# A change to a kernel

A Trainium2 kernel in Tile. Each change is traced through the code before it is run; then its result is given, and at the end why.

## The inputs

From the reference program:

~~~python
D_MODEL = 1024
BATCH = 1
SEQ = 1024
DEPTH = 1
ATT_HEAD_DIM = 64
D_ATT = D_MODEL // 2
N_ATT_HEADS = D_ATT // ATT_HEAD_DIM
D_CONV = D_MODEL // 2
N_CONV_GROUPS = 8
CONV_WIDTH = 31
Q_BLOCK = 128
LN_EPS = 1e-5
GATE_INIT_STD = 0.02
DEEPNORM_ALPHA = (2 * DEPTH) ** 0.25
DEEPNORM_BETA = (8 * DEPTH) ** -0.25
IN_WIDTHS = (D_ATT, D_ATT, D_ATT, D_ATT, D_CONV, D_CONV, D_CONV, D_MODEL, D_MODEL)
D_IN = sum(IN_WIDTHS)
_first_inputs = first_inputs
_narrow_inputs = first_inputs
DEPTH_2 = 2
NORM_EPS = 1e-5
N_EVEN = (DEPTH_2 + 1) // 2
N_ODD = DEPTH_2 // 2
POOL_WINDOWS = (2, 4, 8, 16)
N_POOL_GROUPS = len(POOL_WINDOWS)
POOL_WIDTH = D_MODEL
POOL_GC = POOL_WIDTH // N_POOL_GROUPS
CONV_WIDTH_2 = D_MODEL
CONV_K = 3
EVEN_WIDTH = POOL_WIDTH + CONV_WIDTH_2
EVEN_IN = POOL_WIDTH + 3 * CONV_WIDTH_2 + EVEN_WIDTH
HEAD_DIM = 64
N_HEADS = D_MODEL // HEAD_DIM
N_KV_HEADS = 2
GROUP = N_HEADS // N_KV_HEADS
ATTN_WIDTH = N_HEADS * HEAD_DIM
WINDOW = 128
CHUNK = 64
def setup_inputs(seed=0):
    out = dict(first_inputs(seed))
    for name, value in second_inputs(seed + 1).items():
        if name != "x":
            out[name + "_2"] = value
    for name, value in third_inputs(seed + 2).items():
        if name != "x":
            out[name + "_3"] = value
    return out
def setup_inputs(seed=0):
    import zlib
    import numpy as np
    out = dict(_drawn_inputs(seed))
    spreads = {}
    factors = {'b_out_odd_2': 8.0, 'conv_b_3': 2.735, 'ple_norm_w_3': 4.041}
    for name, (base, spread) in spreads.items():
        noise = np.random.default_rng([zlib.crc32(name.encode()), seed]).standard_normal(out[name].shape)
        drawn = base * np.exp(spread * noise) if base else spread * noise
        out[name] = __import__('jax').numpy.asarray(drawn.astype(out[name].dtype))
    for name, factor in factors.items():
        out[name] = (out[name] * factor).astype(out[name].dtype)
    return out
~~~

## The kernel

This version passes the check below. Parts that the changes do not touch are left out, as marked.

~~~python
import math
from contextlib import ExitStack, contextmanager
import numpy as np
import concourse.bass as bass
import concourse.tile as tile
from concourse import mybir
F32 = mybir.dt.float32
F32R = mybir.dt.float32r
BF16 = mybir.dt.bfloat16
I32 = mybir.dt.int32
AF = mybir.ActivationFunctionType
ALU = mybir.AluOpType
# ... lines 13 to 15 left out
S = 1024
D = 1024
HALF = 512
# ... lines 19 to 27 left out
def halves():
    return ((0, slice(0, HALF)), (1, slice(HALF, S)))
def half(h):
    return slice(h * HALF, (h + 1) * HALF)
# ... lines 32 to 51 left out
class Core:
    def __init__(self, ctx, tc, I):
        self.tc, self.nc, self.I = tc, tc.nc, I
        nc = self.nc
        self.cp = ctx.enter_context(tc.tile_pool(name="consts", bufs=1))
        self.wp = ctx.enter_context(tc.tile_pool(name="weights", bufs=3))
        self.pp = ctx.enter_context(tc.tile_pool(name="psum", bufs=4, space=PSUM))
# ... lines 59 to 64 left out
    def constants(self):
        nc = self.nc
        self.ident = self.const("ident", (128, 128))
        self.ones = self.cp.tile([128, 128], F32, name="ones")
        nc.gpsimd.memset(self.ones, 1.0)
        self.identb = self.cp.tile([128, 128], BF16, name="identb")
        nc.gpsimd.tensor_copy(self.identb, self.ident)
    def n(self, base):
        self.uid += 1
        return f"{base}_{self.uid}"
    @contextmanager
    def pool(self, name, bufs=1, side=None):
# ... lines 77 to 80 left out
    def const(self, name, shape, dt=F32, pool=None):
        t = (pool or self.cp).tile(list(shape), dt, name=name)
        self.nc.sync.dma_start(t, self.I[name])
        return t
    def mm_bank(self):
        return self.pp.tile([128, HALF], F32, tag="mm", name=self.n("mm"), bufs=3)
    def aux_bank(self):
        return self.pp.tile([128, HALF], F32, tag="aux", name=self.n("aux"), bufs=2)
# ... lines 89 to 102 left out
        ps = self.mm_bank()
        for i in range(n):
            nc.tensor.matmul(ps[:, 0:128], a, a, start=i == 0, stop=i == n - 1)
    def split_into(self, src, hi, lo, eng=None):
        self.nc.scalar.copy(hi, src)
        (eng or self.nc.gpsimd).tensor_sub(lo, src, hi.bitcast(F32))
    def mm3(self, ps, w, x, half, first=True, last=True, cols=slice(None)):
        hi, lo = w
        n, total = 0, 3 * x.n
        for k in range(x.n):
            xh, xl = x.at(k, half)
            for a, b in ((hi, xh), (hi, xl), (lo, xh)):
                ins = self.nc.tensor.matmul(ps, a[:, k, :], b[:, cols], start=first and n == 0, stop=last and n == total - 1).ins
                if self.pin is not None:
                    self.after(ins, self.pin)
                    self.pin = None
                n += 1
            if self.hooks and k in (x.n // 2 - 1, x.n - 1):
                self.mark = ins
# ... lines 122 to 124 left out
    def dense(self, srcs, x, evac, group=1):
        self.dense_list([(src, lambda hf, ps, i=i: evac(i, hf, ps)) for i, src in enumerate(srcs)], x, group)
    def dense_list(self, items, x, group=1):
        load = lambda its: [self.weight(src, x.n, 128) for src, _ in its]
        for g in range(0, len(items), group):
# ... lines 130 to 136 left out
            for h in range(2):
                for w, (_, evac) in zip(loaded, its):
                    self.one(w, x, h, evac)
    def dense_half(self, srcs, x, evac, h, cols=slice(0, HALF), eng=None):
        for i, src in enumerate(srcs):
            self.one(self.weight(src, x.n, 128, eng), x, h, lambda hf, ps, i=i: evac(i, ps), cols)
    def one(self, w, x, h, evac, cols=slice(0, HALF)):
        ps = self.mm_bank()[:, 0:cols.stop - cols.start]
        self.mm3(ps, w, x, h, cols=cols)
        evac(h, ps)
        self.tick()
    def tick(self):
        for _ in range(min(self.rate, len(self.bg))):
# ... lines 150 to 153 left out
    def tables(self, name):
        pre = self.nc.scalar.preload_act_table_set(name).ins
        for i in self.users:
            self.after(pre, i)
        self.pre, self.users = pre, []
    def after(self, ins, first):
        self.tc.add_manual_dep(ins, first.name, mybir.DependencyInfo(mybir.DependencyClass.NoSync, mybir.DependencyReason.DATA), reason="tables")
    def act(self, out, in_, func, **kw):
        ins = self.nc.scalar.activation(out, in_, func, **kw).ins
        if self.pre is not None:
            self.after(ins, self.pre)
        self.users.append(ins)
    def in_turn(self, ins):
        if self.mark is not None:
            self.after(ins.ins, self.mark)
            self.turned = ins.ins
    def rsqrt(self, pool, v, n):
# ... lines 171 to 177 left out
        for _ in range(3):
            a, z = t(), t()
            nc.vector.scalar_tensor_tensor(a, y, -0.5, y, op0=ALU.mult, op1=ALU.mult)
            nc.vector.tensor_mul(a, a, v)
            nc.vector.scalar_tensor_tensor(z, a, 1.5, y, op0=ALU.add, op1=ALU.mult)
            y = z
        return y
    def exp(self, pool, x):
        nc, shape = self.nc, list(x.shape)
        n, t = (pool.tile(shape, F32, name=self.n("exp")) for _ in range(2))
        b = pool.tile(shape, I32, name=self.n("expb"))
        ts = nc.vector.tensor_scalar
        ts(n, x, 1.0 / math.log(2.0), 1000.0, op0=ALU.mult, op1=ALU.min)
        ts(n, n, -1000.0, ROUND, op0=ALU.max, op1=ALU.add)
        nc.vector.tensor_scalar_add(n, n, -ROUND)
        for c in LN2:
            nc.vector.scalar_tensor_tensor(x, n, -c, x, op0=ALU.mult, op1=ALU.add)
        ts(x, x, 1.0, -1.0, op0=ALU.min, op1=ALU.max)
        self.act(t, x, AF.Tanh, scale=0.5)
        ts(x, t, -1.0, 1.0, op0=ALU.mult, op1=ALU.add)
        nc.vector.reciprocal(x, x)
        nc.vector.scalar_tensor_tensor(x, t, 1.0, x, op0=ALU.add, op1=ALU.mult)
# ... lines 200 to 205 stand in the diff
    def stat_bank(self):
        self.turn = (self.turn + 1) % len(self.stat_tags)
        tag = self.stat_tags[self.turn]
        return self.aux_bank() if tag == "aux" else self.pp.tile([128, HALF], F32, tag="stat", name=self.n("stat"), bufs=1)
    def col_sums(self, ps, at, accs, n=4):
        for b in range(n):
            for i, acc in enumerate(accs):
                self.in_turn(self.nc.tensor.matmul(ps[:, at + b:at + b + 1], acc[:, b * 128:(b + 1) * 128], self.ones[:, 0:1],
                                                   start=i == 0, stop=i == len(accs) - 1))
    def spread(self, pool, col, tag, n=4, bufs=2):
        ps = self.stat_bank()
        for b in range(n):
            self.in_turn(self.nc.tensor.matmul(ps[:, b * 128:(b + 1) * 128], col[:, b:b + 1].to_broadcast([128, 128]),
                                               self.ident, start=True, stop=True))
        row = pool.tile([128, n * 128], F32, tag=tag, name=self.n(tag), bufs=bufs)
        self.nc.scalar.copy(row, ps[:, :n * 128])
        return row
    def inverse_rms(self, pool, accs, eps, dim, n=4):
        ps = self.stat_bank()
        self.col_sums(ps, 0, accs, n)
        v = pool.tile([128, n], F32, tag=f"rmsv{n}", name=self.n("rmsv"), bufs=2)
        self.nc.vector.tensor_scalar(v, ps[:, 0:n], 1.0 / dim, eps, op0=ALU.mult, op1=ALU.add)
        return self.rsqrt(pool, v, n)
class Squares:
    def __init__(self, K, pool, n=HALF, tag="sq", bufs=2, key=0, engines=None):
        self.engines = engines or (K.nc.vector, K.nc.gpsimd)
        self.K, self.pool, self.n, self.tag, self.bufs, self.key, self.accs, self.count = K, pool, n, tag, bufs, key, [], 0
    def add(self, src, scale=1.0):
        K, nc = self.K, self.K.nc
        T = lambda tag, bufs: self.pool.tile([128, self.n], F32, tag=tag, name=K.n(tag), bufs=bufs)
        i = self.count % 2
        if self.count < 2:
            self.accs.append(T(f"{self.tag}{self.key}{i}", 1))
            nc.scalar.activation(self.accs[i], src, AF.Square, scale=scale)
        else:
            sq = T(self.tag, self.bufs)
# ... lines 242 to 248 left out
    def __init__(self, K, tmp, y, gcol, eps, keys=(0, 1)):
        self.K, self.tmp, self.y, self.gcol, self.eps, self.keys = K, tmp, y, gcol, eps, keys
# ... lines 251 to 258 left out
        K = self.K
        self.row[hf] = K.spread(K.ypools[0], K.inverse_rms(self.tmp, self.acc[hf].total(), self.eps, D), "row")
def block1(K, hold, g0, then):
# ... lines 262 to 265 left out
    K.spill = {}
    K.tables("sigmoid_and_others")
    es1, ex = ExitStack(), ExitStack()
    p1, px = left(es1, "p1"), right(ex, "px")
    x = Act(K, 8, "x", (px, px))
    bin_ = p1.tile([128, 44], F32, name="b_in")
    with K.pool("pr") as pr:
        K.warm(37)
        K.first = [K.weight_tiles(8, 128) for _ in range(2)]
        def weight(i, ks):
            raw, hi, lo = (t[:, ks] for t in K.first[i])
            nc.sync.dma_start(raw, w_in[(20, 16)[i]][:, ks])
            K.split_into(raw, hi, lo, nc.vector)
        def put(ks, hf):
            for k in ks:
                raw = pr.tile([128, HALF], F32, name=f"xraw{k}{hf}")
                nc.sync.dma_start(raw, I["xT"][k][:, half(hf)])
                x.put(k, hf, raw, nc.vector)
        a, b = slice(0, 4), slice(4, 8)
        weight(0, a)
        put([0], 0)
        weight(1, a)
        put([1, 2, 3], 0)
        weight(0, b)
        weight(1, b)
        put(range(4, 8), 0)
# ... lines 292 to 301 stand in the diff
        K.stat_tags = "stat",
        cz, az = attention1(K, pb, bin_, x, v, mask)
    es1.close()
    K.stat_tags = "stat", "aux"
    el = ExitStack()
    if True:
        pl = left(el, "pl")
        lng, lnb = K.const("ln_g", (128, 8), pool=pl), K.const("ln_b", (128, 8), pool=pl)
        with ExitStack() as em:
            pm = left(em, "pm")
            m = Act(K, 8, "m", (pm, pm))
            with K.pool("pz") as pz:
                merge(K, pm, pz, m, cz, az)
            ex.close()
            hp = right(hold, "h")
            h = [hp.tile([128, S], F32, name=f"h{e}") for e in range(8)]
            K.ypools = [right(hold, "ya"), None]
            n0 = Norm(K, pl, K.activation(), g0, 1e-5, keys=(0, 0))
            ln = [LayerNorm(K, pl, D, 1e-5, bufs=4, engines=e) for e in (None, (nc.vector, nc.vector))]
            w_out = [I["w_out"][e] for e in range(8)]
            cross = {}
# ... lines 323 to 348 left out
            def finish(hf, engines=None):
                t = [a[:, half(hf)] for a in h]
                sg, rows = Squares(K, pl, bufs=4, key="g", engines=engines), []
# ... lines 352 to 354 left out
                def factors():
# ... lines 356 to 359 left out
                    T = lambda: pl.tile([128, 4], F32, tag="rmsv", name=K.n("rmsv"), bufs=5)
                    v, q, u = T(), T(), T()
# ... lines 362 to 367 left out
                    rows.extend([r, K.rsqrt(pl, u, 4)])
                def scale():
                    r = K.spread(pl, rows[0], "lnrow", bufs=1)
# ... lines 371 to 375 left out
                def row():
                    n0.row[hf] = K.spread(K.ypools[0], rows[1], "row")
# ... lines 378 to 383 left out
        K.ypools[1] = right(hold, "yb")
        center, factors, scale, row = finish(1, (nc.vector, nc.vector))
        K.hooks, K.pinned = [center] + wait(5) + [factors] + wait(1) + [scale] + wait(2) + [row], True
        more = then(h, n0)
        K.pinned = False
        el.close()
    return h, n0, more
class LayerNorm:
    def __init__(self, K, pool, dim, eps, n=HALF, bufs=2, engines=None):
        self.engines = engines
        self.K, self.pool, self.dim, self.eps, self.n, self.bufs, self.count = K, pool, dim, eps, n, bufs, 0
    def add(self, t, eng=None):
        K, nc = self.K, self.K.nc
# ... lines 397 to 405 left out
    def center(self, t, more=None):
        K, nc = self.K, self.K.nc
        row = K.stat_bank()[:, :self.n]
        K.in_turn(nc.tensor.matmul(row, K.ones, self.s, start=True, stop=True))
        self.sq = Squares(K, self.pool, self.n, "sq", self.bufs, engines=self.engines)
        for e, a in enumerate(t):
# ... lines 412 to 419 left out
def spilled(K, name, j, hs, t):
    if (name, j) not in K.spill:
        K.spill[name, j] = K.dp.tile([128, S], F32, name=K.n("sp_" + name))
    K.nc.sync.dma_start(K.spill[name, j][:, hs], t)
def projections(K, pa, bin_, x, v):
    nc, I = K.nc, K.I
    w_in = I["w_in"]
    cw = K.const("conv_w", (128, 4, 31), pool=pa)
    cb = K.const("conv_b", (128, 4), pool=pa)
    bv = K.const("b_v", (128, 512), pool=pa)
    items = []
    def conv_tile(j):
        sb = pa.tile([128, S], F32, tag="sig", name=K.n("sig"), bufs=3)
        cpad = pa.tile([128, 30 + S], F32, tag="cpad", name=K.n("cpad"), bufs=4)
        nc.gpsimd.memset(cpad[:, :30], 0.0)
        o = pa.tile([128, S], F32, tag="co", name=K.n("co"), bufs=2)
        def evb(hf, ps):
            K.act(sb[:, half(hf)], ps, AF.Sigmoid, bias=bin_[:, 20 + j:21 + j])
        def eva(hf, ps):
            nc.vector.scalar_tensor_tensor(cpad[:, 30 + hf * HALF:30 + (hf + 1) * HALF], ps, bin_[:, 16 + j:17 + j],
                                           sb[:, half(hf)], op0=ALU.add, op1=ALU.mult)
            if hf == 1:
                K.bg.append(first)
                K.bg.extend(lambda tap=tap: tapped(tap) for tap in range(29, -1, -1))
                K.bg.append(lambda: spilled(K, "conv", j, slice(0, S), o))
        def first():
            nc.vector.tensor_scalar(o, cpad[:, 30:30 + S], cw[:, j, 30:31], cb[:, j:j + 1], op0=ALU.mult, op1=ALU.add)
        def tapped(tap):
            nc.vector.scalar_tensor_tensor(o, cpad[:, tap:tap + S], cw[:, j, tap:tap + 1], o, op0=ALU.mult, op1=ALU.add)
        items.append((w_in[20 + j], evb))
        items.append((w_in[16 + j], eva))
    K.rate = 4
    for j in range(4):
        conv_tile(j)
    for hf in range(2):
        ps = [K.mm_bank() for _ in range(2)]
        for k in range(8):
            for (_, wh, wl), p in zip(K.first, ps):
                xh, xl = x.at(k, hf)
                for n, (a, b) in enumerate(((wh, xh), (wh, xl), (wl, xh))):
                    nc.tensor.matmul(p, a[:, k, :], b, start=k + n == 0, stop=k + n == 9)
        for p, (_, evac) in zip(ps, items):
            evac(hf, p)
    K.dense_list(items[2:], x)
    for c in range(2):
        wa, wb = K.weight(I["w_v"][c, 0], 4, 256), K.weight(I["w_v"][c, 1], 4, 256)
        for tb in range(8):
            ps = K.mm_bank()
            n = 0
            for k in range(8):
                wh, wl = (wa, wb)[k // 4]
                xh, xl = x.at(k, tb // 4)
                ts = slice(tb % 4 * 128, (tb % 4 + 1) * 128)
                for a, b in ((xh, wh), (xl, wh), (xh, wl)):
                    nc.tensor.matmul(ps[:, :256], a[:, ts], b[:, k % 4, :], start=n == 0, stop=n == 23)
                    n += 1
            nc.vector.tensor_add(v[:, tb, c * 256:(c + 1) * 256], ps[:, :256], bv[:, c * 256:(c + 1) * 256])
            K.tick()
    def gate(name, col):
        def ev(i, hf, ps):
            t = pa.tile([128, HALF], F32, tag="gt", name=K.n("gt"), bufs=3)
            g = pa.tile([128, HALF], F32, tag="gs", name=K.n("gs"), bufs=2)
# ... lines 482 to 489 left out
def conv_branch(K, pb):
    nc = K.nc
    lg, lb = K.const("conv_ln_g", (128, 4), pool=pb), K.const("conv_ln_b", (128, 4), pool=pb)
    Q = 256
    T = lambda tag, bufs: pb.tile([128, Q], F32, tag=tag, name=K.n(tag), bufs=bufs)
    def stretch(q):
        hs, ln, t = slice(q * Q, (q + 1) * Q), LayerNorm(K, pb, 512, 1e-5, Q, 1), []
        def load():
            for j in range(4):
                t.append(T("lnt", 4))
# ... lines 500 to 504 left out
        def gated(j):
# ... lines 506 to 508 left out
            z, g = T("sq", 1), T("lnsum", 1)
# ... lines 510 to 518 left out
    return [s for q in range(S // Q) for s in stretch(q)]
def attention1(K, pb, bin_, x, v, mask):
    nc, I = K.nc, K.I
    w_in = I["w_in"]
    b8 = pb.tile([128, 4], F32, name="b8")
    nc.vector.tensor_scalar_mul(b8, bin_[:, 0:4], 0.125)
    qk = {}
    def project(name, p):
        hi = pb.tile([128, S], F32R, tag=name + "h", name=K.n(name + "h"), bufs=2)
        lo = pb.tile([128, S], F32R, tag=name + "l", name=K.n(name + "l"), bufs=2)
        qk[name, p] = (hi, lo)
        def ev(_, hf, ps):
            hs = half(hf)
            f = pb.tile([128, HALF], F32, tag="qkf", name=K.n("qkf"), bufs=2)
# ... lines 533 to 538 left out
    def gate(i):
        def ev(_, hf, ps):
            t = pb.tile([128, HALF], F32, tag="gt", name=K.n("gt"), bufs=1)
# ... lines 542 to 546 left out
    K.bg += conv_branch(K, pb)
    late = []
    K.rate = 2
    for p in range(4):
# ... lines 551 to 554 left out
        (qh, ql), (kh, kl) = qk["q", p], qk["k", p]
        for n in range(8):
            tb = n if p < 3 else 7 - n
            with K.tc.high_priority(offset=2000):
                o = attention_step(K, pb, p, tb, qh, ql, kh, kl, v, mask, o if n % 4 else None)
                if n % 4 == 3:
                    hs = half(tb // 4)
                    zt = pb.tile([128, HALF], F32, tag="zt", name=K.n("zt"), bufs=1)
# ... lines 563 to 566 left out
                    else:
                        late.append((tb // 4, zt))
# ... lines 569 to 571 left out
    def gated(c):
        a = Act(K, 4, None, None)
        a.t = {(j, hf): x.t[2 * j + hf, c] for j in range(4) for hf in range(2)}
        return a
    def load(a, name, j, tag):
        t = pb.tile([128, S], F32, tag=tag, name=K.n("ld"), bufs=4)
        nc.sync.dma_start(t, K.spill[name, j])
        for hf in (1, 0):
            a.put(j, hf, t[:, half(hf)], nc.vector)
    cz, az = gated(0), gated(1)
    for j in range(4):
        load(cz, "cz", j, "e")
    for j in range(3):
        load(az, "az", j, "z")
    for hf, t in late:
        az.put(3, hf, t, nc.vector)
    return cz, az
def attention_step(K, pb, p, tb, qh, ql, kh, kl, v, mask, o):
    nc = K.nc
    L = (tb + 1) * 128
# ... lines 592 to 612 stand in the diff
        nc.vector.tensor_tensor(e[:, :L], e[:, :L], z[:, :L], op=ALU.max)
        nc.vector.tensor_tensor_scan(e[:, rev], e[:, rev], e[:, rev], 0.0, op0=ALU.add, op1=ALU.bypass)
        nc.vector.tensor_sub(z[:, :L], z[:, :L], e[:, :L])
        K.act(z[:, :L], z[:, :L], AF.Exp)
        wt = pb.tile([128, 8, 128], F32, tag="wt", name=K.n("wt"), bufs=3)
        for s0 in range(0, tb + 1, 4):
            ns = min(4, tb + 1 - s0)
            pt = K.tp_bank()
            for i in range(ns):
                nc.tensor.transpose(pt[:, i * 128:(i + 1) * 128], z[:, (s0 + i) * 128:(s0 + i + 1) * 128], K.ident)
            src = pt[:, :ns * 128].rearrange("p (a b) -> p a b", b=128)
            if hh == 0:
                nc.scalar.copy(wt[:, s0:s0 + ns, :], src)
            else:
                nc.vector.tensor_copy(wt[:, s0:s0 + ns, :], src)
        wts.append(wt)
    if o is None:
        o = K.mm_bank()
    oc = slice((tb % 4) * 128, (tb % 4) * 128 + 128)
    for sb in range(tb + 1):
        for hh in range(2):
            hd = 2 * p + hh
            nc.tensor.matmul(o[hh * 64:hh * 64 + 64, oc], v[:, sb, hd * 64:hd * 64 + 64], wts[hh][:, sb, :],
                             start=sb == 0, stop=sb == tb)
    return o
def merge(K, pm, pz, m, cz, az):
    nc, I = K.nc, K.I
    K.tables("sigmoid_and_others")
    b2 = K.const("b_conv_proj", (128, 8), pool=pm)
# ... lines 642 to 645 left out
        ps = {}
# ... lines 647 to 663 left out
def even(K, h, norm, pe):
# ... lines 665 to 667 left out
    cw = K.const("conv_w_2", (128, 8, 3), pool=pe)
    psc = K.const("pool_scale_2", (128, 8), pool=pe)
    ic = K.const("pool_count", (128, 4, 16), pool=pe)
    row2, sz, wp, up = {}, {}, {}, {}
    def silu_z(j):
        def ev(hf, ps):
            if hf == 0 and j not in sz:
                sz[j] = pe.tile([128, S], F32, tag="sz", name=K.n("sz"), bufs=2)
# ... lines 676 to 686 left out
    def padded():
        t = pe.tile([128, 16 + S], F32, tag="up", name=K.n("up"), bufs=3)
# ... lines 689 to 696 left out
    def pooled_group(g, pg, m):
        w = 2 << g
        pl = []
        for i in range(2):
# ... lines 701 to 704 left out
            while sh < w:
                n = padded()
                nc.vector.tensor_add(n[:, 16:], s[:, 16:], s[:, 16 - sh:16 + S - sh])
# ... lines 708 to 713 left out
            hi = pg.tile([128, S], F32R, tag="plh", name=K.n("plh"), bufs=2)
            lo = pg.tile([128, S], F32R, tag="pll", name=K.n("pll"), bufs=2)
# ... lines 716 to 735 left out
    def conv_tile(j, m):
        cu = pe.tile([128, 16 + S], F32, tag="up", name=K.n("cu"), bufs=3)
        t = pe.tile([128, 16 + S], F32, tag="up", name=K.n("cv"), bufs=3)
        nc.gpsimd.memset(cu[:, 14:16], 0.0)
        def evc(_, hf, ps):
            nc.vector.tensor_mul(t[:, half(hf)], ps, row2[hf])
        def evh(_, hf, ps):
# ... lines 743 to 748 left out
        def evb(_, hf, ps):
# ... lines 750 to 763 left out
    sz[2] = third.enter_context(K.pool("pt", side="right")).tile([128, S], F32, name="sz2")
# ... lines 765 to 791 left out
def rope_tables(K, pool):
    nc, I = K.nc, K.I
    cs = pool.tile([128, S], F32, name="rope_c")
    sn = pool.tile([128, S], F32, name="rope_s")
    f = K.const("rope_freq", (128, 2), pool=pool)
    pi = pool.tile([128, S], I32, name="rope_i")
    nc.sync.dma_start(pi, I["positions_2"].to_broadcast([128, S]))
# ... lines 799 to 808 left out
    K.act(cs, cs, AF.Sin, scale=0.5)
# ... lines 810 to 812 left out
class Odd:
    def __init__(self, K, h, norm, po, pq, rope):
        nc = K.nc
        self.K, self.h, self.norm, self.po, self.pq, self.rope = K, h, norm, po, pq, rope
        self.bo = K.const("b_in_odd_2", (128, 18), pool=po)
        self.sink = K.const("attn_sinks_2", (128, 8, 2), pool=po)
# ... lines 819 to 821 left out
        self.mask = po.tile([128, 4, 256], BF16, name="swmask")
        m32 = K.const("sw_mask", (128, 256), pool=pq)
        for i in range(4):
            nc.vector.tensor_copy(self.mask[:, i, :], m32)
        nc.vector.memset(self.mask[:, 0, 0:128], NEG)
# ... lines 827 to 830 left out
        self.K.nc.scalar.activation(f, f, AF.Identity, scale=scale, bias=b)
        return f
    def gate(self, j):
        K, nc = self.K, self.K.nc
        def ev(hf, ps):
            if hf == 0:
                self.z[j] = self.po.tile([128, S], F32, tag="z", name=K.n("z"), bufs=2)
# ... lines 838 to 844 left out
    def rotated(self, col, scale, b, tag, bufs, out, key):
        K, nc = self.K, self.K.nc
        swap = [i ^ 8 if i < 16 else i for i in range(32)]
        cs, sn = self.rope
        def ev(hf, ps):
            hs = half(hf)
            if hf == 0:
                out[key] = tuple(self.po.tile([128, S], F32R, tag=tag + c, name=K.n(tag + c), bufs=bufs) for c in "hl")
# ... lines 853 to 856 left out
            nc.vector.tensor_mul(f, f, cs[:, hs])
            nc.vector.tensor_add(f, f, sw)
            K.split_into(f, out[key][0][:, hs], out[key][1][:, hs])
        return K.I["w_in_odd_2"][col], ev
    def query(self, j):
        return self.rotated(j, 0.125, self.b8[:, j:j + 1], "q", 2, self.q, j)
    def values(self):
        K, nc = self.K, self.K.nc
        self.v = self.po.tile([128, 8, 128], F32, name="v_t")
        def ev(hf, ps):
            f = self.linear(ps, hf, 1.0, self.bo[:, 9:10])
            pt = K.tp_bank()
            for i in range(4):
                nc.tensor.transpose(pt[:, i * 128:(i + 1) * 128], f[:, i * 128:(i + 1) * 128], K.ident)
            nc.scalar.copy(self.v[:, 4 * hf:4 * hf + 4, :], pt.rearrange("p (a b) -> p a b", b=128))
        return K.I["w_in_odd_2"][9], ev
    def inputs(self):
        keys = self.rotated(8, 1.0, self.bo[:, 8:9], "k", 1, self.q, "k")
        self.K.dense_list([keys, self.values(), self.query(0), self.gate(0)], self.norm.y, group=4)
    def step(self, j, t0, o):
# ... lines 877 to 894 stand in the diff
            nc.vector.tensor_tensor(m[:, 0:2], m[:, 0:2], sk, op=ALU.max)
            nc.vector.tensor_scalar_mul(m[:, 2:4], m[:, 0:2], -1.0)
            nc.vector.tensor_sub(m[:, 4:6], sk, m[:, 0:2])
            K.act(m[:, 4:6], m[:, 4:6], AF.Exp)
            p = po.tile([128, 2, 256], F32, tag="p", name=K.n("p"), bufs=3)
            for i in range(2):
                K.act(p[:, i, :], sc[:, i, :], AF.Exp, bias=m[:, 2 + i:3 + i], accum_out=m[:, 6 + i:7 + i])
            nc.vector.tensor_add(m[:, 6:8], m[:, 6:8], m[:, 4:6])
            nc.vector.reciprocal(m[:, 6:8], m[:, 6:8])
            for i in range(2):
                nc.vector.tensor_scalar_mul(p[:, i, :], p[:, i, :], m[:, 6 + i:7 + i])
            pt = K.tp_bank()
            for i in range(2):
                for b in range(2):
                    if t0 + i + b > 0:
                        c = (2 * i + b) * 128
                        nc.tensor.transpose(pt[:, c:c + 128], p[:, i, b * 128:(b + 1) * 128], K.ident)
            w = po.tile([128, 4, 128], F32, tag="pt", name=K.n("pt"), bufs=4)
            c = 1 if t0 == 0 else 0
            src = pt[:, c * 128:].rearrange("p (a b) -> p a b", b=128)
            if hh:
                nc.scalar.copy(w[:, c:, :], src)
# ... lines 917 to 919 left out
        for i in range(2):
            tb = t0 + i
            bs = [b for b in range(2) if tb - 1 + b >= 0]
            for b in bs:
                for hh in range(2):
                    nc.tensor.matmul(o[hh * 64:hh * 64 + 64, tb % 4 * 128:(tb % 4 + 1) * 128],
                                     self.v[:, tb - 1 + b, hh * 64:hh * 64 + 64], ws[hh][:, 2 * i + b, :], start=b == bs[0], stop=b == 1)
    def pair(self, j, beside):
        K, nc = self.K, self.K.nc
        self.om[j] = K.dp.tile([128, S], F32, name=K.n("sp_om"))
        for tb in range(0, 8, 2):
            with K.tc.high_priority(offset=2000):
                if tb % 4 == 0:
                    o = K.mm_bank()
                self.step(j, tb, o)
            if tb // 2 in beside:
                beside[tb // 2]()
            if tb % 4 == 2:
                with K.tc.high_priority(offset=2000):
                    z = self.z[j][:, half(tb // 4)]
                    nc.vector.tensor_mul(z, o, z)
                    nc.sync.dma_start(self.om[j][:, half(tb // 4)], z)
def odd(K, h, norm, gf, g3):
    nc, I = K.nc, K.I
    y = norm.y
    with K.pool("po") as po:
# ... lines 946 to 958 left out
        with K.pool("tn2") as tn:
            n2 = Norm2(K, tn, None, gf, g3, 1e-5, 1e-6)
            bo = K.const("b_out_odd_2", (128, 8), pool=tn)
# ... lines 962 to 971 left out
            def out(hf, es):
                K.dense_half([w[e] for e in es], m, lambda i, ps: ev(es[i], hf, ps), hf)
# ... lines 974 to 989 left out
class Norm2(Norm):
# ... lines 991 to 993 left out
        super().__init__(K, tmp, y, g12, eps1, keys=(0, 0))
# ... lines 995 to 1002 left out
    def finish(self, hf, h):
        K, nc, tmp = self.K, self.K.nc, self.tmp
        ps = K.stat_bank()
# ... lines 1006 to 1022 left out
        else:
            for step in self.store(h, hf, tmp, r1):
                step()
    def store(self, h, hf, pool, r1):
        K, nc = self.K, self.K.nc
        row1 = K.spread(pool, r1, "row1", bufs=1)
        def step(k):
            if hf == 0:
                self.x[k] = K.dp.tile([128, S], F32, name=K.n("sp_x"))
# ... lines 1032 to 1034 left out
        return [lambda k=k: step(k) for k in range(8)]
# ... lines 1036 to 1048 left out
SB = 2
class S5:
    def __init__(self, K):
        self.K = K
        dram = lambda name, shape: K.dp.tile(list(shape), F32, name=name)
        self.uD, self.yD, self.kD = dram("s5uD", (8, 128, S)), dram("s5yD", (64, 16, 8, 128)), dram("s5kD", (64, 16, 256))
        self.gD, self.hD = dram("s5gD", (8, 128, 4, 2, 128)), dram("s5hD", (8, 128, 4, 2, 128))
        self.tD = dram("s5tD", (2, 128, 2, 2, 32))
    def matrices(self, pool):
        K, nc = self.K, self.K.nc
# ... lines 1059 to 1064 left out
        steps = [clear]
        for hb in range(2):
            steps += self.powers(pool, hb)
            for sb in range(16 // SB):
                steps += self.batch(pool, hb, sb)
        return steps
    def powers(self, pool, hb):
        K, nc, I = self.K, self.K.nc, self.K.I
        P, V = 16, nc.vector
        pairs = slice(hb * P, (hb + 1) * P)
# ... lines 1075 to 1082 left out
        def begin():
            tp = t["pool"] = tmp.enter_context(K.pool("s5t"))
            steps = K.const("s5_steps", (128, 8), pool=tp).unsqueeze(1).to_broadcast(sh)
            dt = load(tp, "log_dt", (128, P))
            K.exp(tp, dt)
            for src, dst in (("a_re", "re"), ("a_im", "im")):
# ... lines 1089 to 1091 left out
                V.tensor_tensor(part(tp, dst + "8", sh), y.unsqueeze(2).to_broadcast(sh), steps, op=ALU.mult)
# ... lines 1093 to 1110 left out
        def power():
# ... lines 1112 to 1123 left out
            for n, (r, i) in enumerate(((r8, i8), (r16, i16))):
                T = part(tp, f"turn{n}", (128, 2, 2, P))
                for k in range(2):
                    V.tensor_copy(T[:, k, k], r)
                V.tensor_copy(T[:, 0, 1], i)
                V.tensor_scalar_mul(T[:, 1, 0], i, -1.0)
                for k in range(2):
                    nc.sync.dma_start(self.tD[n][:, k, :, pairs], T[:, k])
# ... lines 1132 to 1149 left out
        def fetch(*names):
            r = [pool.tile([128, P, 16], F32, tag=f"s5in{i}", name=K.n("s5in"), bufs=1) for i in range(2)]
            for x, n in zip(r, names):
# ... lines 1153 to 1167 left out
    def cmul(self, pool, out_r, out_i, x, p, neg):
        (xr, xi), (pr, pi), eng = x, p, self.K.nc.gpsimd
        T = lambda: pool.tile([128, SB, 9, 16], F32, tag="cmul", name=self.K.n("cmul"), bufs=1)[:, :, :out_r.shape[2], :]
        t = T()
# ... lines 1172 to 1174 left out
        t = T()
# ... lines 1176 to 1181 left out
    def batch(self, pool, hb, sb):
        K, nc = self.K, self.K.nc
        ps_, p0 = slice(sb * SB, (sb + 1) * SB), hb * 16 + sb * SB
        at = (p0 // 4, slice(None), slice(p0 % 4, p0 % 4 + SB))
# ... lines 1186 to 1188 left out
        def inject():
# ... lines 1190 to 1197 left out
            nc.scalar.copy(gt, pt.rearrange("p (a c b) -> p a c b", c=2, b=128))
# ... lines 1199 to 1204 left out
        def taps():
            bd = pool.tile([128, SB, 2, 32], F32, tag="s5bd", name=K.n("s5bd"), bufs=1)
            nc.gpsimd.memset(bd, 0.0)
            for par in range(2):
                r = slice(par * 64, par * 64 + 64)
                for c in range(2):
                    nc.gpsimd.tensor_copy(bd[r, :, c, par * 16:par * 16 + 16], self.b[c][r, ps_, :])
            kt = K.aux_bank()
# ... lines 1213 to 1217 left out
            nc.scalar.copy(ks, kt[0:SB * 32, 0:128])
            nc.sync.dma_start(self.kz[p0 * 32:(p0 + SB) * 32, 128:256], ks)
        return [inject, outputs, taps]
    def inject(self, X, U, pool, bt):
        K, nc = self.K, self.K.nc
        g = pool.tile([128, 4, 2, 128], F32, tag="s5g", name=K.n("s5g"), bufs=2)
        nc.sync.dma_start(g, self.gD[bt])
        for c in range(2):
            x = K.score_bank()
# ... lines 1227 to 1231 left out
            if c:
                nc.scalar.copy(dst, src)
# ... lines 1234 to 1236 left out
    def carry(self, X, bt, c0):
        nc, ps_ = self.K.nc, slice(bt * 4, bt * 4 + 4)
        n = (126 - c0) // 2 + 1
        sh = (128, 2, 4, n)
        for s in range(2):
            t = self.tmp.tile([128, HALF], F32, tag="th", name=self.K.n("s5ca"), bufs=2)
            t = t[:, 0:8 * n].rearrange("p (a b c) -> p a b c", a=2, b=4)
            x = X[:, s, ps_, c0 - 1:126:2].unsqueeze(1).to_broadcast(sh)
            f = self.turn[:, s, :, ps_].unsqueeze(3).to_broadcast(sh)
            nc.vector.tensor_tensor(t, x, f, op=ALU.mult)
            o = X[:, :, ps_, c0:127:2]
            nc.vector.tensor_add(o, o, t)
    def recur(self, X, pool):
        nc, sh = self.K.nc, (128, 2, 2, 32)
        def step(c):
# ... lines 1252 to 1255 left out
        return [lambda c=c: step(c) for c in range(3, 127, 2)]
    def outputs(self, X, U, pool, bt):
        K, nc = self.K, self.K.nc
# ... lines 1259 to 1261 left out
        L = pool.tile([128, 8, 128], F32, tag="s5L", name=K.n("s5L"), bufs=2)
        for j in range(8):
            src = self.kD[bt * 8:bt * 8 + 8, :, 128 - 16 * j:256 - 16 * j].rearrange("g h c -> h g c")
            (nc.sync, nc.scalar)[j % 2].dma_start(L[j * 16:j * 16 + 16], src)
        Y = pool.tile([128, 8, 128], F32, tag="s5Y", name=K.n("s5Y"), bufs=2)
        ys = [K.score_bank(), K.score_bank()]
        at = lambda par, i, c0: ys[par][:, i * 128 + c0:(i + 1) * 128]
        for i in range(4):
            for par in range(2):
                nc.tensor.matmul(at(par, i, 0), L[:, 2 * i + par, :], U(8 * bt + 2 * i + par), start=i == 0, stop=False)
        for i in range(4):
            for c in range(2):
                for par in range(2):
                    r = slice(par * 64, par * 64 + 64)
                    nc.tensor.matmul(at(par, i, 1), h[r, i, c, :], X[r, c, bt * 4 + i, 0:127], start=False, stop=i == 3 and c == 1)
        for par in range(2):
            dst = Y.rearrange("p (a b) c -> p a b c", b=2)[:, :, par, :]
            src = ys[par].rearrange("p (a b) -> p a b", b=128)
            if par:
                nc.scalar.copy(dst, src)
# ... lines 1282 to 1286 left out
class SSD:
    def __init__(self, K, norm, store, pd, pc):
        self.K, self.norm, self.store, self.pd, self.pc = K, norm, store, pd, pc
        self.mixd, self.groups = {}, {}
    def constants(self):
        K, nc, pd = self.K, self.K.nc, self.pd
        self.tri, self.after = K.const("tri", (128, 128), pool=pd), K.const("after", (128, 128), pool=pd)
        self.after1 = pd.tile([128, 128], F32R, name="after1")
        nc.scalar.copy(self.after1, self.after)
        self.cw, self.cb = K.const("conv_w_3", (128, 16, 4), pool=pd), K.const("conv_b_3", (128, 16), pool=pd)
        nc.gpsimd.tensor_scalar_mul(self.cw, self.cw, 0.5)
        nc.gpsimd.tensor_scalar_mul(self.cb, self.cb, 0.5)
        self.Dh, self.nw = K.const("ssd_D_3", (128, 16), pool=pd), K.const("ssd_norm_w_3", (128, 8), pool=pd)
# ... lines 1300 to 1302 left out
    def times(self, tp):
        K, nc, I, pool = self.K, self.K.nc, self.K.I, self.pd
# ... lines 1305 to 1310 left out
        b, al = K.const("dt_bias_3", (128, 16), pool=tp), K.const("A_log_3", (128, 16), pool=tp)
        bc = lambda x: x.unsqueeze(1).to_broadcast((128, 8, 16))
        x, e, s, q, p = (tp.tile(sh, F32, name=K.n("sp")) for _ in range(5))
# ... lines 1314 to 1318 left out
        def steps():
# ... lines 1320 to 1340 left out
        def decays():
            r = []
            for name, m in (("ecs", self.tri), ("dec", self.after), ("tot", K.ones)):
                ps = K.aux_bank()
# ... lines 1345 to 1349 left out
        return [lambda: product(0), lambda: product(1), steps, lambda: None, lambda: None, decays]
    def conv_in(self, g, i):
        K, nc, pool, cw = self.K, self.K.nc, self.pc, self.cw
# ... lines 1353 to 1355 left out
        def ev(_, hf, ps):
# ... lines 1357 to 1371 left out
    def to_time(self, src, dst, at):
        K, nc = self.K, self.K.nc
        for b in range(2):
# ... lines 1375 to 1380 left out
            if b:
                nc.scalar.copy(o, i)
            else:
                nc.vector.tensor_copy(o, i)
    def rest(self, g, pool):
        K, nc, y = self.K, self.K.nc, self.norm.y
        sz = pool.tile([128, 8, 256], F32, tag="szt", name=K.n("szt"), bufs=2)
        wz = [K.weight(K.I["w_z_3"][g, i], 4, 256) for i in range(2)]
        for tb in range(8):
            ps = K.mm_bank()
            n = 0
            for k in range(8):
                wh, wl = wz[k // 4]
                xh, xl = y.at(k, tb // 4)
                ts = slice(tb % 4 * 128, (tb % 4 + 1) * 128)
                for p, q in ((xh, wh), (xl, wh), (xh, wl)):
                    nc.tensor.matmul(ps[:, :256], p[:, ts], q[:, k % 4, :], start=n == 0, stop=n == 23)
                    n += 1
            z = sz[:, tb, :]
            nc.scalar.activation(z, ps[:, :256], AF.Copy, scale=self.zc[:, tb:tb + 1])
# ... lines 1401 to 1415 left out
    def scan(self, g, pool):
        K, nc = self.K, self.K.nc
        t, xt, bt, sz = self.groups[g]
        CT, BT = t[3], t[2]
        hs = slice(4 * g, 4 * g + 4)
# ... lines 1421 to 1424 left out
        for c in range(8):
            cs = slice(c * 128, (c + 1) * 128)
            ps = K.aux_bank()
            for n, a in enumerate(self.ap):
# ... lines 1429 to 1453 left out
            if c < 7:
                xw = pool.tile([128, 256], F32, tag="xw", name=K.n("xw"), bufs=2)
                nc.gpsimd.tensor_tensor(v64(xw), v64(x), h64(self.dec[:, c, hs]), op=ALU.mult)
                pn = K.aux_bank()
# ... lines 1458 to 1480 left out
        K, sz = self.K, self.groups[g][3]
# ... lines 1482 to 1485 left out
    def leave(self, g, b, i, pool):
        K, nc, e = self.K, self.K.nc, 2 * g + i
        if b == 0:
            self.mixd[e] = K.dp.tile([128, S], F32, name=K.n("sp_mb"))
# ... lines 1490 to 1496 left out
def block3(K, h, norm, s5, out):
# ... lines 1498 to 1502 left out
    dram = lambda name: K.dp.tile([128, S], F32, name=K.n(name))
    zsd, ygd, mad = [{e: dram(n) for e in range(8)} for n in ("sp_zs", "sp_yg", "sp_ma")]
    U = lambda g: h[g // 8][:, g % 8 * 128:(g % 8 + 1) * 128]
    with K.pool("sd") as pd, K.pool("sc") as pc:
# ... lines 1507 to 1518 left out
        with K.pool("s5") as ps5:
# ... lines 1520 to 1554 left out
            with K.pool("s5z") as pz, K.pool("sdt") as tp:
# ... lines 1556 to 1559 left out
                z = lambda es, hf: K.dense_half([win[8 + e] for e in es], y, lambda i, ps: evz(es[i], hf, ps), hf)
# ... lines 1561 to 1569 left out
        with K.pool("ssd") as p:
            ssd.rest(0, p)
            Dc = K.const("s5_D_3", (128, 8), pool=pd)
# ... lines 1573 to 1598 left out
    last(K, h, norm, ssd.mixd, mb, mad, out)
def glu(K, ssd, p, pc, store, ygd, zsd, mad):
    nc, I = K.nc, K.I
    bg = K.const("s5_b_glu_3", (128, 8), pool=K.cp)
# ... lines 1603 to 1618 left out
        K.act(t, ps, AF.Tanh, scale=0.5, bias=bg[:, e:e + 1])
# ... lines 1620 to 1624 left out
    for hf in range(2):
        K.dense_half([I["w_glu_3"][e] for e in range(8)], yg, lambda e, ps: ev(e, hf, ps), hf)
        if hf == 0:
            for e, t in enumerate(early):
                nc.sync.dma_start(t, ssd.mixd[e][:, half(0)])
            K.bg += [lambda e=e, t=t: mb.put(e, 0, t, nc.vector) for e, t in enumerate(early)]
# ... lines 1631 to 1635 left out
def last(K, h, norm, mixd, mb, mad, out):
    nc, I = K.nc, K.I
    gp, gf = K.const("ple_norm_w_3", (128, 8), pool=K.cp), K.const("final_norm_w_3", (128, 8), pool=K.cp)
    K.tables("sigmoid_and_others")
    with K.pool("la") as pl:
        for e in range(8):
            nc.sync.dma_start(h[e], norm.x[e])
        T = lambda n, bufs: pl.tile([128, HALF], F32, tag=n, name=K.n(n), bufs=bufs)
        pa = Act(K, 2, "pa", (pl, pl))
        def load(src, put):
            t = T("ld", 4)
# ... lines 1647 to 1659 left out
        for hf in range(2):
# ... lines 1661 to 1666 left out
            for k in range(2):
                load(I["pT_3"][k][:, half(hf)], lambda t: pa.put(k, hf, t, nc.vector))
        acc, wp = {}, {}
        def ple(e, hf, ps):
            t = T("pg", 2)
# ... lines 1672 to 1678 left out
            K.mm3(pp, (wh[:, i:i + 2, :], wl[:, i:i + 2, :]), pa, hf)
# ... lines 1680 to 1698 left out
def cols(v):
    return np.ascontiguousarray(np.asarray(v).reshape(-1, 128).T)
def rep(v):
    return np.ascontiguousarray(np.broadcast_to(np.asarray(v).reshape(1, -1), (128, np.asarray(v).size)))
def host1(a):
    w = np.asarray(a["w_in"])[0]
    r = {}
    r["xT"] = np.ascontiguousarray(np.asarray(a["x"])[0].T.reshape(8, 128, 1024))
# ... lines 1707 to 1718 left out
    r["att_mask"] = np.where(s < t, 0.0, -1e30).astype(np.float32)
    r["ident"] = np.eye(128, dtype=np.float32)
    return r
def host2(a):
# ... lines 1723 to 1737 left out
    r["attn_sinks_2"] = np.ascontiguousarray(rep(g("attn_sinks_2")[0].reshape(2, 8).T).reshape(128, 8, 2))
# ... lines 1739 to 1754 left out
def host3(a):
# ... lines 1756 to 1783 left out
    r["pT_3"] = np.ascontiguousarray(np.asarray(a["p_3"])[0, 0].T.reshape(2, 128, 1024))
    i, j = np.arange(128)[:, None], np.arange(128)[None]
    r["tri"] = (i <= j).astype(np.float32)
    r["after"] = (i > j).astype(np.float32)
    return r
def program(nc, tc, I, out):
    with ExitStack() as es:
        K = Core(es, tc, I)
# ... lines 1792 to 1797 left out
        h, n0, more = block1(K, es, g0, then)
        g1 = K.const("norm_g_2_1", (128, 8))
        gf, g3 = K.const("final_norm_g_2", (128, 8)), K.const("norm_w_3", (128, 8))
# ... lines 1801 to 1803 left out
def kernel(**inputs):
# ... lines 1805 to 1811 left out
    out = nc.dram_tensor("out", (D, S), F32, kind="ExternalOutput").ap()
# ... lines 1813 to 1815 left out
    return np.ascontiguousarray(r.results[0]["out"].T).reshape(1, S, D)
~~~

## The check

Each version is built for the chip and then run in the instruction-level simulator with its race detector on. The run must end, and the outputs must be finite and agree with the reference within bounds. A version can fail by a data race, a semaphore race, a deadlock, NaN or inf, wrong values, a read of memory that it has not written, or a refusal by the build. The simulator fills memory that was never written with NaN and refuses most reads of bytes that still belong to an earlier tile. Tile gives a tile its slot at its first write; tiles of one tag take their slots in the order in which the code first writes them, while other ready work may be reordered; a deadlock over slots is found when the kernel is built.

## Change 1, to the kernel above

~~~diff
--- before.py
+++ after.py
@@ -200,6 +200,13 @@
         ts(n, n, -127.0, 127.0, op0=ALU.max, op1=ALU.min)
         ts(b, n, 127.0, 8388608.0, op0=ALU.add, op1=ALU.mult)
         nc.vector.tensor_mul(x, x, b.bitcast(F32))
+    def in_order(self, *steps):
+        last = None
+        for step in steps:
+            ins = step.ins
+            if last is not None:
+                self.after(ins, last)
+            last = ins
     def score_bank(self):
         self.turn = (self.turn + 1) % 3
         return self.pp.tile([128, HALF], F32, tag="stat", name=self.n("stat"), bufs=1) if self.turn == 2 else self.aux_bank()
@@ -292,10 +299,9 @@
         nc.gpsimd.dma_start(bin_, I["b_in"])
         put(range(8), 1)
     K.constants()
-    mask = p1.tile([128, 128], BF16, name="attmaskb")
+    mask = K.const("att_mask", (128, 128), pool=p1)
     v = p1.tile([128, 8, 512], F32, name="v")
     with K.pool("pa") as pa:
-        nc.gpsimd.tensor_copy(mask, K.const("att_mask", (128, 128), pool=pa))
         projections(K, pa, bin_, x, v)
     with K.pool("pb") as pb:
         K.tables("natural_log_exp_and_others")
@@ -592,21 +598,20 @@
     ts = slice(tb * 128, (tb + 1) * 128)
     rev = slice(L - 1, None, -1)
     wts = []
-    for hh in range(2):
-        rows = slice(hh * 64, hh * 64 + 64)
-        z = pb.tile([128, S], F32, tag="z", name=K.n("z"), bufs=4)
-        e = pb.tile([128, S], F32, tag="e", name=K.n("e"), bufs=4)
-        nch = 1 if L <= 512 else 2
-        step = (L // 128 + nch - 1) // nch * 128
-        for c0 in range(0, L, step):
-            n = min(step, L - c0)
-            ps = K.aux_bank()
-            diag = c0 + n == L
-            for i, (a, b) in enumerate(((qh, kh), (qh, kl), (ql, kh))):
-                nc.tensor.matmul(ps[:, :n], a[rows, ts], b[rows, c0:c0 + n], start=i == 0, stop=i == 2 and not diag)
-            if diag:
-                nc.tensor.matmul(ps[:, n - 128:n], K.identb, mask, start=False, stop=True)
-            nc.scalar.copy(z[:, c0:c0 + n], ps[:, :n])
+    T = lambda tag: [pb.tile([128, S], F32, tag=tag, name=K.n(tag), bufs=4) for _ in range(2)]
+    zs, es = T("z"), T("e")
+    rows = [slice(hh * 64, hh * 64 + 64) for hh in range(2)]
+    nch = 1 if L <= 512 else 2
+    step = (L // 128 + nch - 1) // nch * 128
+    for c0 in range(0, L, step):
+        n = min(step, L - c0)
+        ps = [K.aux_bank() for _ in range(2)]
+        K.in_order(*(nc.tensor.matmul(o[:, :n], a[r, ts], b[r, c0:c0 + n], start=i == 0, stop=i == 2)
+                     for i, (a, b) in enumerate(((qh, kh), (qh, kl), (ql, kh))) for o, r in zip(ps, rows)))
+        for z, o in zip(zs, ps):
+            nc.scalar.copy(z[:, c0:c0 + n], o[:, :n])
+    for hh, (z, e) in enumerate(zip(zs, es)):
+        nc.gpsimd.tensor_add(z[:, L - 128:L], z[:, L - 128:L], mask)
         nc.vector.tensor_scalar_min(e[:, :L], z[:, :L], 40.0)
         K.act(e[:, :L], e[:, :L], AF.Exp)
         K.act(e[:, :L], e[:, :L], AF.Ln, bias=1.0)
@@ -877,18 +882,15 @@
         K, nc, po, mask = self.K, self.K.nc, self.po, self.mask
         (qh, ql), (kh, kl) = self.q[j], self.q["k"]
         ws = []
-        for hh in range(2):
-            r = slice(hh * 64, hh * 64 + 64)
-            ps = K.score_bank()
-            sc = ps.rearrange("p (a b) -> p a b", a=2)
-            nc.tensor.matmul(ps, K.identb, mask[:, 0:2, :] if t0 == 0 else mask[:, 2:4, :], start=True, stop=False)
-            for i in range(2):
-                tb = t0 + i
-                k0 = max(tb - 1, 0)
-                c = 256 - (tb + 1 - k0) * 128
-                for n, (a, b) in enumerate(((qh, kh), (qh, kl), (ql, kh))):
-                    nc.tensor.matmul(sc[:, i, c:], a[r, tb * 128:(tb + 1) * 128], b[r, k0 * 128:(tb + 1) * 128],
-                                     start=False, stop=i == 1 and n == 2)
+        rows = [slice(hh * 64, hh * 64 + 64) for hh in range(2)]
+        ps = [K.score_bank() for _ in range(2)]
+        scs = [o.rearrange("p (a b) -> p a b", a=2) for o in ps]
+        K.in_order(*([nc.tensor.matmul(o, K.identb, mask[:, 0:2, :] if t0 == 0 else mask[:, 2:4, :], start=True, stop=False) for o in ps]
+                     + [nc.tensor.matmul(sc[:, i, 256 - (tb + 1 - k0) * 128:], a[r, tb * 128:(tb + 1) * 128], b[r, k0 * 128:(tb + 1) * 128],
+                                         start=False, stop=i == 1 and n == 2)
+                        for i, tb, k0 in ((i, t0 + i, max(t0 + i - 1, 0)) for i in range(2))
+                        for n, (a, b) in enumerate(((qh, kh), (qh, kl), (ql, kh))) for sc, r in zip(scs, rows)]))
+        for hh, sc in enumerate(scs):
             sk = self.sink[:, j, hh:hh + 1].to_broadcast([128, 2])
             m = po.tile([128, 8], F32, tag="m", name=K.n("m"), bufs=6)
             nc.vector.tensor_reduce(m[:, 0:2], sc, axis=AX.X, op=ALU.max)
~~~

### Trace

1. The diff, hunk by hunk.
   - Core gains `in_order`, which chains NoSync edges between given instructions.
   - block1: `mask` becomes a float32 const in `p1`, loaded by DMA. The bf16 cast and its source in `pa` go.
   - `attention_step`: both heads' `z`, `e` and score banks are made together (tags "z", "e", "aux"). Row-half matmuls alternate. The mask moves from a matmul with `K.identb` to a gpsimd add. New loops use the names `z`, `o`, `ps`, `es`.
   - `Odd.step`: two `score_bank()` tiles at once, two identity matmuls, then alternating score matmuls.

2. `in_order`. `step.ins` is the field `mm3` takes from its matmul. `self.after(ins, last)` points each instruction at an earlier one, the same direction as in `act`. The generator is fully unpacked before the call, so emission order and edge order agree: for one chunk, (i=0, head 0), (i=0, head 1), (i=1, head 0) and so on to (i=2, head 1). All six are TensorE instructions, so a NoSync edge asks only for queue order. This closes without a cycle.

3. Mask. `K.const("att_mask", (128, 128), pool=p1)` writes all 128 by 128 float32 from `r["att_mask"]`, which is 0 or -1e30, before any step. `p1` grows 256 bytes per partition and `pa` loses 512. `es1.close()` comes after `attention1`, so the tile lives long enough. The add `z[:, L - 128:L] + mask` has float32 SBUF operands only, so GpSimd touches no PSUM. For L=128 it covers columns 0:128, and for L=1024 columns 896:1024, the columns that the old diagonal matmul covered. Adding -1e30 once stays finite.

4. Could two heads in flight collide in PSUM? Head 0 uses partitions 0:64 of the array and head 1 uses 64:128, so they are different row tiles. The Trainium skill's PSUM page says different row tiles must not access one bank at the same time. `ps = [K.aux_bank() for _ in range(2)]` gives two live tiles of tag "aux" with `bufs=2`, so they are different banks. Head 0 stays in one and head 1 in the other. No collision here.

5. Could the pair of aux banks deadlock? Chunk 0 takes both, and two scalar copies free them as far as scores go. At L=1024, `step`=512 and chunk 1 takes both again after those copies. During `attention1`, `K.stat_tags = "stat",` keeps `stat_bank` off aux. Tags "z" and "e" have four slots and a step uses two of each, in one order. Every wait goes to an earlier instruction.

6. Which names does the tail of `attention_step` use? The signature is `attention_step(K, pb, p, tb, qh, ql, kh, kl, v, mask, o)`, and the caller passes `o if n % 4 else None`. The tail reads:
   `if o is None: o = K.mm_bank()`, then `nc.tensor.matmul(o[hh * 64:hh * 64 + 64, oc], ...)`, then `return o`.
   The added code has `for z, o in zip(zs, ps):`. The `o` inside the matmul generator is local to that generator, but this one is a plain for statement in function scope. It rebinds the parameter. Afterwards `o` is `ps[1]`, the second head's score bank of the last chunk, and is never None.

7. Trips by hand, p=0.
   - n=0, tb=0, L=128: scores fill `ps[1][:, 0:128]`; `o` is that aux tile. The value matmuls write its columns 0:128.
   - n=1, tb=1, L=256: the passed `o` is lost. A fresh aux tile holds scores in 0:256, and the value matmuls write 128:256. The first block's output is left behind in an abandoned tile.
   - n=3, tb=3, L=512: one chunk of 512. Value output lands in 384:512, and 0:384 hold raw scores of head 1.
   The caller then builds `zt`, a [128, 512] tile, from the returned `o` in lines partly left out. Three quarters of the result would be scores: finite and wrong.
   - n=7, tb=7, L=1024: `step`=512, and the last chunk fills all 512 columns. Again only 384:512 is output.

8. Trips for p=3, where `tb = n if p < 3 else 7 - n`.
   - n=3, tb=4, L=640: `nch`=2, `step` = (5+1)//2*128 = 384. Chunk 0 writes 384 columns into the first pair. Chunk 1 has n=256 and writes columns 0:256 of the second pair. `o` is that second tile. `oc` is 0:128, so value matmuls write only 0:128. Columns 256:512 of this tile are never written by anyone.
   - n=7, tb=0, L=128: only columns 0:128 of `o` are written, and 128:512 are not.
   At both points n % 4 == 3, so the caller consumes the bank as one half of the sequence into a [128, 512] `zt`, which goes through `late.append((tb // 4, zt))` and `az.put(3, hf, t, nc.vector)` as a full half. The exact reading line is left out, but a 512-column `zt` was formed from a bank gathered over four steps of 128 columns each. The unwritten columns lie in a slot whose bytes belong to earlier aux tiles. The simulator refuses such a read.

9. Does the rebound bank cause a hang earlier? The aux slot is now held until the value matmuls, or until the `zt` read at n=3 and n=7. These depend on the step's own exps, transposes and copies, which need tp banks, "wt" slots and scalar work, none of which needs another aux bank. The next step simply starts its second score bank later. No cycle.

10. `Odd.step`. There the loops over `o` are list comprehensions, and the later loop is `for hh, sc in enumerate(scs)`, so the parameter `o` survives. `score_bank` cycles stat, aux, aux, so any adjacent pair fits. The identity matmul with start=True precedes each bank's scores through the chain and writes all 512 columns. For t0=0, i=0, the slice begins at 256-128=128, the same as the old `c`. Start and stop flags match the old ones. This hunk closes.

11. Weighing. The rebinding of `o` happens on every schedule. Its value error through p=0 to 2 would show only at the final comparison. The reads at p=3, from a tile with 256 and then 384 columns unwritten, come during the run. The forecast is a refused read of bytes never written in that tile, with wrong values as the fallback.

Verdict before the run: it reads memory that it has not written, or goes out of bounds (chance of passing: 2 in 100).

### Result

The version read memory that it had not written, or went out of bounds.

~~~text
RuntimeError: Attempt to read data for psum tensor aux_852_5418 (id: 277) accessed memory that's potentially conflicting with
  - aux_806_5130 (line 88, 
~~~

## Trying a fix

Steps 6 and 8 found it: `for z, o in zip(zs, ps)` rebinds the output bank. `aux_852_5418` (id 277) is read where unwritten; the overlapped `aux_806_5130` is likewise from `aux_bank`, line 88, before the message is cut. The copy loop needs its own name.

~~~diff
--- before.py
+++ after.py
@@ -609,6 +609,6 @@
         K.in_order(*(nc.tensor.matmul(o[:, :n], a[r, ts], b[r, c0:c0 + n], start=i == 0, stop=i == 2)
                      for i, (a, b) in enumerate(((qh, kh), (qh, kl), (ql, kh))) for o, r in zip(ps, rows)))
-        for z, o in zip(zs, ps):
-            nc.scalar.copy(z[:, c0:c0 + n], o[:, :n])
+        for z, bank in zip(zs, ps):
+            nc.scalar.copy(z[:, c0:c0 + n], bank[:, :n])
     for hh, (z, e) in enumerate(zip(zs, es)):
         nc.gpsimd.tensor_add(z[:, L - 128:L], z[:, L - 128:L], mask)
~~~

With the parameter `o` intact, four steps gather four 128-column blocks in one mm bank, so `zt` reads 512 written columns. Aux pairs are again freed by their copies, within two slots. SBUF sizes do not change. The main risk is a fault hidden so far in the float32 mask add or in `Odd.step`; its flags and columns match the old code, so a pass is likely. Chance of passing: 90 in 100.

The patched version passed the check.

The run confirms the rename: the refused read is gone and the values agree in the simulator; the patched version was not run on a chip. The patch cures the fault and gives up nothing of the change. That `zt` reads all 512 columns of the bank is a guess at left-out lines. No run tested the `Odd.step` hunk or the float32 mask alone, and the printed lines show no other place to mend.

## Why change 1 failed

Python's scoping decides the case, and the code shows it: a for statement in a function binds its variable in the whole function, parameters included, while a generator's variable stays inside it. Before the change no for statement bound `o`: each head copied from `ps` directly. By the code a chip would be harmed too: raw scores or stale PSUM would stand in three quarters of each attention output, if the left-out lines read the whole bank (not run).

The trace in hindsight. Step 6 decided it by separating the generator's local `o` from the for statement's, and step 8 gave the arithmetic for p=3. The result supports step 8 on the unseen read, though which pass was refused is only likely. Steps 7 and 8 rest on left-out lines for how `zt` uses the bank. Step 9 rests partly on the unprinted `tp_bank`; the run got past the build to a read, which supports it. The patched version supports steps 3, 5 and 10 in the build and the simulator only, not on a chip.

To carry over. When a rewrite adds a plain for loop to a function, check each loop variable against every name, parameter or local, that was bound before the loop and is still needed after it; comprehension variables are local to the comprehension, for variables are not local to the loop. Then compare the columns written with the columns read at the narrowest last chunk.
